# A change to a kernel

A Trainium2 kernel in Tile for eight cores. Each change is traced through the code before it is run; then its result is given, and at the end why.

## The inputs

From the reference program:

~~~python
D_MODEL = 1024
BATCH = 1
SEQ = 512
DEPTH = 2
ATT_HEAD_DIM = 64
ATT_DIM = D_MODEL // 2
ATT_HEADS = ATT_DIM // ATT_HEAD_DIM
Q_BLOCK = 128
CONV_DIM = D_MODEL // 2
CONV_WIDTH = 3
POOL_WINDOWS = (2, 4, 8, 16)
N_POOL_GROUPS = len(POOL_WINDOWS)
POOL_DIM = D_MODEL // 2
POOL_GROUP_DIM = POOL_DIM // N_POOL_GROUPS
N_BRANCHES = 3
BRANCH_DIM = D_MODEL // 2
IN_COLS = 3 * ATT_DIM + 3 * CONV_DIM + POOL_DIM + N_BRANCHES * D_MODEL
PEER_HEADS = 8
N_KEYS = 128
N_EXPERTS = N_KEYS * N_KEYS
PEER_QUERY_DIM = 256
PEER_HALF_DIM = PEER_QUERY_DIM // 2
PEER_TOPK = 16
PEER_TOKEN_CHUNK = 128
PLE_DIM = 256
RMS_EPS = 1e-6
kernel_name = "hybrid_stickbreak_conv_pool_peer"
_drawn_inputs = setup_float32
def setup_float32(seed: int = 0) -> dict:
    key = jax.random.key(0)
    ks = jax.random.split(key, 20)
    def nrm(k, shape, scale):
        return jax.random.normal(k, shape, jnp.float32) * scale
    return {
        "x": nrm(ks[0], (BATCH, SEQ, D_MODEL), 1.0),
        "p": nrm(ks[1], (DEPTH, BATCH, SEQ, PLE_DIM), 1.0),
        "norm_mix": 1.0 + nrm(ks[2], (DEPTH, D_MODEL), 0.02),
        "w_in": nrm(ks[3], (DEPTH, D_MODEL, IN_COLS), D_MODEL ** -0.5),
        "q_norm": 1.0 + nrm(ks[4], (DEPTH, ATT_HEAD_DIM), 0.02),
        "k_norm": 1.0 + nrm(ks[5], (DEPTH, ATT_HEAD_DIM), 0.02),
        "conv_w": nrm(ks[6], (DEPTH, CONV_WIDTH, CONV_DIM), CONV_WIDTH ** -0.5),
        "pool_w": nrm(ks[7], (DEPTH, N_POOL_GROUPS, POOL_GROUP_DIM, POOL_GROUP_DIM), POOL_GROUP_DIM ** -0.5),
        "pool_scale": 1.0 + nrm(ks[8], (DEPTH, POOL_DIM), 0.02),
        "w_branch": nrm(ks[9], (DEPTH, N_BRANCHES, BRANCH_DIM, D_MODEL), BRANCH_DIM ** -0.5),
        "w_out": nrm(ks[10], (DEPTH, D_MODEL, D_MODEL), D_MODEL ** -0.5),
        "norm_ffn": 1.0 + nrm(ks[11], (DEPTH, D_MODEL), 0.02),
        "w_query": nrm(ks[12], (DEPTH, D_MODEL, PEER_HEADS * PEER_QUERY_DIM), D_MODEL ** -0.5),
        "sub_keys": nrm(ks[13], (DEPTH, PEER_HEADS, 2, N_KEYS, PEER_HALF_DIM), PEER_HALF_DIM ** -0.5),
        "expert_u": nrm(ks[14], (DEPTH, N_EXPERTS, D_MODEL), D_MODEL ** -0.5),
        "expert_v": nrm(ks[15], (DEPTH, N_EXPERTS, D_MODEL), PEER_HEADS ** -0.5),
        "norm_ple": 1.0 + nrm(ks[16], (DEPTH, D_MODEL), 0.02),
        "w_ple_gate": nrm(ks[17], (DEPTH, D_MODEL, D_MODEL), D_MODEL ** -0.5),
        "w_ple_proj": nrm(ks[18], (DEPTH, PLE_DIM, D_MODEL), PLE_DIM ** -0.5),
    }
def setup_float32(seed=0):
    import zlib
    import numpy as np
    out = dict(_drawn_inputs(seed))
    spreads = {}
    factors = {'q_norm': 4.365, 'k_norm': 4.07, 'pool_scale': 2.696, 'norm_ple': 32.829}
    for name, (base, spread) in spreads.items():
        noise = np.random.default_rng([zlib.crc32(name.encode()), seed]).standard_normal(out[name].shape)
        drawn = base * np.exp(spread * noise) if base else spread * noise
        out[name] = __import__('jax').numpy.asarray(drawn.astype(out[name].dtype))
    for name, factor in factors.items():
        out[name] = (out[name] * factor).astype(out[name].dtype)
    return out
def setup_inputs():
    return {k: jnp.asarray(v).astype(jnp.bfloat16) for k, v in setup_float32(0).items()}
~~~

## The kernel

This version passes the check below. Parts that the changes do not touch are left out, as marked.

~~~python
import numpy as np
import ml_dtypes
import concourse.bass as bass
import concourse.tile as tile
from concourse import mybir
F32 = mybir.dt.float32
BF = mybir.dt.bfloat16
F16 = mybir.dt.float16
I32 = mybir.dt.int32
ACT = mybir.ActivationFunctionType
ALU = mybir.AluOpType
GROUP = [list(range(8))]
CORES = ("core_a", "core_b", "hbm")
EPS = 1e-6
KEY_SCALE = 8000.0
KEY_TOP = 129500.0
KEY_FLOOR = 1500.0
def input_shard_spec():
    return {
        "conv_w": (None, None, CORES),
        "pool_w": (None, ("core_a", "core_b"), None, "hbm"),
        "pool_scale": (None, CORES),
        "expert_u": (None, CORES, None),
        "expert_v": (None, CORES, None),
        "w_branch": (None, None, None, CORES),
        "sub_keys": (None, CORES, None, None, None),
        "w_query": (None, None, CORES),
    }
def _consts():
# ... lines 30 to 34 left out
    c["mask"] = (p[:, None] < p[None, :]).astype(np.float64)
    c["blk"] = (p[:, None] // 64 == p[None, :] // 64) / 64.0
    c["iota"] = np.broadcast_to(np.repeat(p, 8)[None, :], (128, 1024)).astype(np.float64)
    off, cols, n = {}, [], 0
    for k, v in c.items():
        off[k] = (n, v.shape[1])
        cols.append(v)
        n += v.shape[1]
    f16 = np.concatenate(cols, axis=1).astype(np.float16)
    bf = np.concatenate([c["ident"], np.ones((128, 128)) / 1024.0], axis=1).astype(ml_dtypes.bfloat16)
    i32 = np.broadcast_to(p, (128, 128)).astype(np.int32).copy()
    core = np.zeros((8, 516), np.float32)
    for r in range(8):
        g = r // 2
        win = (2, 4, 8, 16)[g]
        core[r, 0:4] = [1.0 if i <= g else 0.0 for i in range(4)]
        core[r, 4:] = 1.0 / np.minimum(np.arange(512) + 1, win)
    return f16, off, bf, i32, core
def kernel(tc: tile.TileContext, ins: dict, outs: list) -> None:
    nc = tc.nc
    V, A, G, PE, SP = nc.vector, nc.scalar, nc.gpsimd, nc.tensor, nc.sync
# ... lines 56 to 59 left out
    d_i32 = nc.inline_tensor(i32c, name="c_i32")
    d_core = nc.inline_tensor(corec, name="c_core")
    pid = nc.sync.partition_id()
    with tc.sbuf_pool(name="w", bufs=1) as W, tc.psum_pool(name="ps", bufs=1) as P:
        def psum(shape, u, dt=F32):
            return P.tile(shape, dt, name=f"c{u}", tag=f"c{u}", bufs=2)
        def psum_big(shape, dt=F32):
            return P.tile(shape, dt, name="hv", tag="hv", bufs=2)
        def psum_fill(shape, dt=F32):
            return P.tile(shape, dt, name="fl", tag="fl", bufs=2)
        def tmp(shape, dt, name, bufs=1):
            return W.tile(shape, dt, name=name, tag=name, bufs=bufs)
        x4 = []
        for t in range(4):
            x = W.tile([128, 1024], BF, name=f"x{t}", tag=f"ut{12 + t}")
            SP.dma_start(out=x[:], in_=ins["x"][0, t * 128 : t * 128 + 128, :])
            x4.append(x)
        cbf = W.tile([128, 256], BF, name="cbf")
        A.dma_start(out=cbf[:], in_=d_bf[:, :])
        identb, mean = cbf[:, 0:128], cbf[:, 128:256]
        cf = W.tile([128, f16c.shape[1]], F16, name="cf")
        A.dma_start(out=cf[:, 0:128], in_=d_f16[:, 0:128])
        smn = W.tile([48, 128], BF, name="smn")
# ... lines 83 to 85 left out
        sm = W.tile([10, 128], BF, name="sm")
        G.memset(sm[:], 0.0)
        G.dma_start(out=sm[0:2, 0:64], in_=ins["q_norm"][:, :])
        G.dma_start(out=sm[0:2, 64:128], in_=ins["k_norm"][:, :])
        G.dma_start(out=sm[2:8, 0:64], in_=ins["conv_w"][:, :, :].rearrange("l j c -> (l j) c"))
        G.dma_start(out=sm[8:10, 0:64], in_=ins["pool_scale"][:, :])
        G.dma_start(out=cf[:, 128:], in_=d_f16[:, 128:])
        C = {k: cf[:, a : a + n] for k, (a, n) in off.items()}
        iota = C["iota"].rearrange("p (i t) -> p i t", t=8)
        epst = W.tile([128, 3], F32, name="epst")
# ... lines 96 to 98 left out
        def transposed(src, n, name):
            ps = psum_fill([128, n], BF)
            PE.transpose(ps[:], src[:], identb[0:n, 0:n])
            t = W.tile([128, n], F32, name=name)
            V.tensor_copy(t[:], ps[:])
            return t
        smt = transposed(smn, 48, "smt")
        def newton(x, n):
            a = tmp([128, n], F32, f"na{n}", 2)
            r = tmp([128, n], F32, f"nr{n}", 2)
            V.tensor_scalar(r[:].bitcast(I32), x[:].bitcast(I32), -0.5, float(0x5F3759DF), ALU.mult, ALU.add)
            for _ in range(2):
                V.scalar_tensor_tensor(a[:], x[:], -0.5, r[:], ALU.mult, ALU.mult)
                V.tensor_tensor(a[:], a[:], r[:], ALU.mult)
                V.scalar_tensor_tensor(r[:], a[:], 1.5, r[:], ALU.add, ALU.mult)
            return r
        def first_norm(u):
            ss = tmp([128, 2], F32, "ss", 2)
            for t in range(2):
                sq = W.tile([128, 1024], BF, name="xsq", tag=f"ut{8 + u * 2 + t}")
                xt = x4[u * 2 + t]
                if t:
                    V.scalar_tensor_tensor(sq[:], xt[:], 1.0, xt[:], ALU.mult, ALU.mult, accum_out=ss[:, t : t + 1])
                else:
                    A.activation(sq[:], xt[:], ACT.Square, accum_out=ss[:, t : t + 1])
            x = tmp([128, 2], F32, "rx2", 2)
            V.tensor_scalar(x[:], ss[:], 1.0 / 1024.0, EPS, ALU.mult, ALU.add)
            r = newton(x, 2)
            X = W.tile([128, 8, 8, 32], F16, name=f"X{u}", tag=f"X{u}")
            for t in range(2):
                xn = W.tile([128, 1024], F16, name="xnat", tag=f"ut{4 + u * 2 + t}")
                V.tensor_scalar(xn[:], x4[u * 2 + t][:], r[:, t : t + 1], None, ALU.mult)
                pt = psum_big([128, 8, 128], F16)
                for m in range(8):
                    PE.transpose(pt[:, m, :], xn[:, m * 128 : m * 128 + 128], C["ident"])
                if t:
                    for m in range(8):
                        A.activation(
                            X[:, 4:8, m, :], pt[:, m, :].rearrange("p (r j) -> p r j", r=4), ACT.Copy, scale=smt[:, m : m + 1]
                        )
                else:
                    V.tensor_tensor(
                        X[:, 0:4, :, :].rearrange("p r m j -> p m r j"),
                        pt[:].rearrange("p m (r j) -> p m r j", r=4),
                        smt[:, 0:8].unsqueeze(2).unsqueeze(3).to_broadcast([128, 8, 4, 32]),
                        ALU.mult,
                    )
            return X
        def load_own():
            w["xs"] = []
            for u in range(2):
                xs = W.tile([32, 1024], BF, name=f"xs{u}", tag="ex", bufs=2)
                SP.dma_start(out=xs[:], in_=ins["x"][0, bass.ds(pid * 32 + u * 256, 32), :])
                w["xs"].append(xs)
        def own_tokens():
            h = []
            for u in range(2):
                xs = w["xs"][u]
                pst = psum_big([128, 8, 32], BF)
                for m in range(8):
                    PE.transpose(pst[:, m, :], xs[:, m * 128 : m * 128 + 128], identb[0:32, 0:32])
                t = W.tile([128, 8, 32], F32, name=f"h{u}")
                V.tensor_copy(t[:], pst[:])
                h.append(t)
            return h
        def rms(which, l, u):
            o = which * 16 + l * 8
            sq = tmp([128, 8, 32], BF, "sq", 2)
            A.activation(sq[:], h[u][:], ACT.Square)
            hg = tmp([128, 8, 32], F32, "hg", 2)
            G.tensor_tensor(hg[:], h[u][:], smt[:, o : o + 8].unsqueeze(2).to_broadcast([128, 8, 32]), ALU.mult)
            ms = psum([128, 32], u)
            for m in range(8):
                PE.matmul(ms[:], lhsT=mean, rhs=sq[:, m, :], start=(m == 0), stop=(m == 7))
            x = tmp([128, 32], F32, "rx", 2)
            V.tensor_scalar(x[:], ms[:], EPS, None, ALU.add)
            r = newton(x, 32)
            xn = tmp([128, 8, 32], F16, "xn", 2)
            V.tensor_tensor(xn[:], hg[:], r[:].unsqueeze(1).to_broadcast([128, 8, 32]), ALU.mult)
            return xn
        def exchange(dst, src, u, **pattern):
            with tc.collective(
                replica_groups=GROUP, shared_outs=[dst[0]], sems=1, stream=f"u{u}"
            ) as cc:
                n = cc.remote_dma_broadcast_einops(dst[1], src, remote_sem=cc.sems[0], **pattern)
                cc.wait_inc(cc.sems[0], n or 16, acquire=[dst[0]])
        def allgather(xn, u):
            X = W.tile([128, 8, 8, 32], F16, name=f"X{u}", tag=f"X{u}")
            exchange((X[:], X[:]), xn[:], u, repeat="R p m t -> S p R m t")
            return X
        def v3(ap):
            return ap.rearrange("p (r j) -> p r j", r=8)
        def pace(first, behind):
            tc.add_manual_dep(
                first.ins, behind.ins.name, mybir.DependencyInfo(mybir.DependencyClass.Sync, mybir.DependencyReason.DATA),
                reason="pace",
            )
        def tables(name, behind):
            with tc.issue_after(behind.ins):
                A.preload_act_table_set(name)
        def load_in(l, behind=None):
            w = {}
            w["win"] = win = W.tile([128, 8, 7, 128], BF, name="win", tag="win")
            wv = ins["w_in"][l, :, :].rearrange("(m p) n -> p m n", p=128)
            for i in (0, 1, 2, 3, 4, 5):
                if i == 2 and l == 0:
                    SP.dma_start(out=cc_[:], in_=d_core[bass.ds(pid, 1), :].to_broadcast([128, 516]))
                t, o = ((0, 0), (0, 64), (1, 0), (1, 64), (2, 0), (2, 64))[i]
                d = SP.dma_start(out=win[:, :, t, o : o + 64], in_=wv[:, :, bass.ds(pid * 64 + i * 512, 64)])
                if behind:
                    pace(d, behind)
                if i > 1:
                    load_branch(l, w, (i - 2,))
            SP.dma_start(out=win[:, :, 3, :], in_=wv[:, :, bass.ds((pid >> 1) * 128 + 3072, 128)])
            for b in range(3):
                SP.dma_start(out=win[:, :, 4 + b, :], in_=wv[:, :, bass.ds(pid * 128 + 3584 + b * 1024, 128)])
                load_branch(l, w, (4 + b,))
            load_branch(l, w, (7,))
            w["pw"] = pw = W.tile([128, 64], BF, name="pw", tag="pw")
            SP.dma_start(out=pw[:], in_=ins["pool_w"][l, 0, :, :])
            return w
        def load_branch(l, w, rs):
            if "wb" not in w:
                w["wb"] = W.tile([128, 3, 4, 128], BF, name="wb", tag="wb")
            for r in rs:
                for b in range(3):
                    SP.dma_start(
                        out=w["wb"][r * 16 : r * 16 + 16, b, :, :],
                        in_=ins["w_branch"][l, b, r * 64 : r * 64 + 64, :].rearrange("(k p) d -> p k d", p=16),
                    )
        def load_query(l, w):
            w["wq"] = wq = W.tile([128, 8, 256], BF, name="wq", tag="wq")
            SP.dma_start(out=wq[:], in_=ins["w_query"][l, :, :].rearrange("(k p) n -> p k n", p=128))
            w["skn"] = skn = W.tile([128, 2, 128], BF, name="skn", tag="skn")
            SP.dma_start(out=skn[:], in_=ins["sub_keys"][l, 0, :, :, :].rearrange("t k c -> k t c"))
        def load_embed(l, w):
            for u in range(2):
                w[f"pn{u}"] = pn = W.tile([32, 256], BF, name=f"pn{u}", tag=f"pn{u}")
                SP.dma_start(out=pn[:], in_=ins["p"][l, 0, bass.ds(pid * 32 + u * 256, 32), :])
            w["wpp"] = wpp = W.tile([128, 2, 1024], BF, name="wpp", tag="wpp")
            SP.dma_start(out=wpp[:], in_=ins["w_ple_proj"][l, :, :].rearrange("(k p) n -> p k n", p=128))
        def load_wo(l, w):
            if l == 0:
                wo = W.tile([128, 8, 1024], BF, name="wo", tag="wo")
                halves = [wo[:, 0:4, :], wo[:, 4:8, :]]
            else:
                halves = [W.tile([128, 4, 1024], BF, name=f"wo{i}", tag=f"GR{i}")[:] for i in range(2)]
            w["wo"] = halves
            for i in range(2):
                SP.dma_start(
                    out=halves[i], in_=ins["w_out"][l, i * 512 : i * 512 + 512, :].rearrange("(k p) n -> p k n", p=128)
                )
        def mixer(l, u, w, st):
            win = w["win"]
            X = allgather(rms(0, l, u), u) if l else first_norm(u)
            yield
            def proj(ps, t):
                for m in range(8):
                    st["mm"] = PE.matmul(v3(ps), lhsT=win[:, m, t, :], rhs=X[:, :, m, :], start=(m == 0), stop=(m == 7))
            pqk = psum([128, 2, 256], u)
            proj(pqk[:, 0, :], 0)
            st["gate"] = st["mm"]
            sqk = tmp([128, 256], F16, "sqk")
            A.activation(sqk[:], pqk[:, 0, :], ACT.Square)
            PE.matmul(pqk[:, 1, :], lhsT=C["blk"], rhs=sqk[:], start=True, stop=True)
            rk = tmp([128, 256], F32, "rk")
            A.activation(rk[:], pqk[:, 1, :], ACT.Ln, bias=epst[:, 0:1])
            A.activation(rk[:], rk[:], ACT.Exp, scale=-0.5)
            qT = tmp([64, 256], F16, "qT")
            kT = tmp([64, 256], F16, f"kT{u}")
            V.scalar_tensor_tensor(qT[:], pqk[0:64, 0, :], smq[0:64, l : l + 1], rk[0:64, :], ALU.mult, ALU.mult)
            V.scalar_tensor_tensor(
                kT[:], pqk[64:128, 0, :], smq[64:128, l : l + 1], rk[64:128, :], ALU.mult, ALU.mult
            )
            pvc = psum([128, 256], u)
            proj(pvc[:], 1)
            vT = tmp([64, 256], F16, "vT")
            A.copy(vT[:], pvc[0:64, :])
            cb = tmp([64, 256], F32, "cb")
            A.copy(cb[:], pvc[64:128, :])
            pv = psum([128, 2, 64], u, F16)
            for t in range(2):
                PE.transpose(pv[:, t, :], vT[:, t * 128 : t * 128 + 128], C["ident"][0:64, 0:64])
            vn = tmp([128, 2, 64], F16, f"vn{u}")
            V.tensor_copy(vn[:], pv[:])
            st[f"kT{u}"], st[f"vn{u}"] = kT, vn
            BRs = tmp([64, 3, 256], F16, "BRs", 2)
            pcc = psum_fill([128, 256])
            proj(pcc[:], 2)
            cu = tmp([64, 256], F32, "cu")
            A.copy(cu[:], pcc[64:128, :])
            tcv = tmp([64, 258], F32, f"tcv{u}")
            if u == 0:
                G.memset(tcv[:, 0:2], 0.0)
            else:
                V.tensor_copy(tcv[:, 0:2], st["tcv"][:, 256:258])
            st["tcv"] = tcv
            V.tensor_tensor(tcv[:, 2:258], pcc[0:64, :], cu[:], ALU.mult)
            cw = 2 + 3 * l
            yc = tmp([64, 256], F32, "yc")
            V.tensor_scalar(yc[:], tcv[:, 0:256], smq[0:64, cw : cw + 1], None, ALU.mult)
            V.scalar_tensor_tensor(yc[:], tcv[:, 1:257], smq[0:64, cw + 1 : cw + 2], yc[:], ALU.mult, ALU.add)
            V.scalar_tensor_tensor(yc[:], tcv[:, 2:258], smq[0:64, cw + 2 : cw + 3], yc[:], ALU.mult, ALU.add)
            V.tensor_tensor(BRs[:, 1, :], yc[:], cb[:], ALU.mult)
            ppu = psum_fill([128, 256])
            proj(ppu[:], 3)
            sA = tmp([128, 272], F32, f"sA{u}")
            if u == 0:
                G.memset(sA[:, 0:16], 0.0)
            else:
                V.tensor_copy(sA[:, 0:16], st["sA"][:, 256:272])
            st["sA"] = sA
            A.copy(sA[:, 16:272], ppu[:])
            sB = tmp([128, 272], F32, "sB")
            sC = tmp([128, 272], F32, "sC")
            cur, nxt, lo = sA, sB, 0
            for i in range(4):
                d = 1 << i
                lo += d
                V.scalar_tensor_tensor(
                    nxt[:, lo:272], cur[:, lo - d : 272 - d], cc_[:, i : i + 1], cur[:, lo:272], ALU.mult, ALU.add
                )
                cur, nxt = nxt, (sC if nxt is sB else sB)
            V.tensor_tensor(nxt[:, 16:272], cur[:, 16:272], cc_[:, 4 + u * 256 : 260 + u * 256], ALU.mult)
            pl = tmp([128, 256], F16, "pl")
            V.tensor_tensor(pl[:], nxt[:, 16:272], sA[:, 16:272], ALU.subtract)
            ppl = psum([128, 256], u)
            PE.matmul(ppl[0:64, :], lhsT=w["pw"][:], rhs=pl[:], start=True, stop=True)
            A.activation(BRs[:, 2, :], ppl[0:64, :], ACT.Copy, scale=smq[0:64, 8 + l : 9 + l])
            mask2 = C["mask"].unsqueeze(1).to_broadcast([128, 2, 128])
            def diag(ap):
                return ap[:, 0:384].rearrange("p (b q) -> p b q", b=3)[:, 0:3:2, :]
            banks = []
            for kind in ("tri", "low")[: u + 1]:
                n = 384 if kind == "tri" else 512
                src = st[f"kT{u if kind == 'tri' else 0}"]
                z = psum([128, 512], u)
                PE.matmul(z[:, 0:256], lhsT=src[:, 0:128], rhs=qT[:], start=True, stop=True)
                if kind == "tri":
                    PE.matmul(z[:, 256:384], lhsT=src[:, 128:256], rhs=qT[:, 128:256], start=False, stop=True, skip_group_check=True)
                else:
                    PE.matmul(z[:, 256:512], lhsT=src[:, 128:256], rhs=qT[:], start=False, stop=True, skip_group_check=True)
                e = W.tile([128, 512], F32, name="e", tag="tm", bufs=3)
# ... lines 342 to 355 left out
            for kind, n, z, sf, s16 in banks:
                def acc(o, lhsT, rhs, stop=False):
                    PE.matmul(o, lhsT=lhsT, rhs=rhs, start=False, stop=stop, skip_group_check=True)
                acc(z[:, 0:n], C["ntri"], s16[:, 0:n])
# ... lines 360 to 367 left out
                ag = W.tile([128, 512], F32, name="ag", tag="tm", bufs=3)
# ... lines 369 to 376 left out
                if kind == "tri":
                    PE.matmul(
                        po[0:64, 128:256], lhsT=vk[:, 1, :], rhs=wt[:, 256:384], start=False, stop=last, skip_group_check=True
                    )
                else:
                    PE.matmul(
                        po[0:64, :], lhsT=vk[:, 1, :], rhs=wt[:, 256:512], start=False, stop=last, skip_group_check=True
                    )
                first = False
            st[f"att{u}"] = V.tensor_copy(BRs[:, 0, :], po[0:64, :])
            BR = tmp([128, 4, 3, 256], F16, "BR")
            exchange(
                (BR[:], BR[:].rearrange("p k b t -> p k (b t)")), BRs[:].rearrange("p b t -> p (b t)"), u,
                repeat="R (k p) f -> S (R p) k f", sizes={"p": 16},
            )
            yield
            GT = tmp([128, 3, 256], F16, "GT")
            pg = psum_fill([128, 2, 256])
            for j in range(2):
                proj(pg[:, j, :], 4 + j)
            ge = tmp([128, 3, 256], F32, "ge")
            V.tensor_scalar(ge[:, 0:2, :], pg[:], -1.0, 40.0, ALU.mult, ALU.min)
# ... lines 399 to 403 left out
            A.activation(ge[:], ge[:], ACT.Ln, bias=epst[:, 2:3])
            st["exp"] = A.activation(GT[:], ge[:], ACT.Exp, scale=-1.0)
            yield
            tb = tmp([128, 3, 256], F16, "tb")
            for js in ((1, 2), (0,)):
                pb = psum([128, 2, 256], u)
                for jj, j in enumerate(js):
                    for k in range(4):
                        st["mm"] = PE.matmul(pb[:, jj, :], lhsT=w["wb"][:, j, k, :], rhs=BR[:, k, j, :], start=(k == 0), stop=(k == 3))
                a, b = js[0], js[-1] + 1
                V.tensor_tensor(tb[:, a:b, :], GT[:, a:b, :], pb[:, 0 : b - a, :], ALU.mult)
            mx = tmp([128, 256], F16, "mx")
            V.tensor_tensor(mx[:], tb[:, 1, :], tb[:, 2, :], ALU.add)
            V.tensor_tensor(mx[:], mx[:], tb[:, 0, :], ALU.add)
            MX = tmp([128, 8, 32], F16, "MX", 2)
            exchange((MX[:], MX[:]), v3(mx[:]), u, rearrange="R p S f -> S p R f")
            yield
            ph = psum([128, 8, 32], u)
            for m in range(8):
                for k in range(8):
# ... lines 424 to 429 left out
        def route(l, u, w, st):
            xn = rms(1, l, u)
            X = allgather(xn, u)
# ... lines 433 to 449 left out
            E = tmp([128, 2, 2, 128], F32, "E")
# ... lines 451 to 454 left out
            VI = tmp([128, 2, 2, 2, 16], F32, "VI")
# ... lines 456 to 471 left out
            CV = tmp([128, 4, 54], F32, "CV")
# ... lines 473 to 493 left out
            TK = tmp([128, 2, 16], F32, "TK")
# ... lines 495 to 501 left out
            TI = tmp([128, 3, 2, 16], I32, "TI")
# ... lines 503 to 506 left out
            TF = tmp([128, 2, 3, 16], F16, "TF")
# ... lines 508 to 525 left out
            IC = tmp([128, 3, 32], F16, "IC", 2)
            exchange((IC[:], IC[:]), v3(St[:]), u, rearrange="R (k p) S f -> S (R p) k f", sizes={"p": 16})
            yield
            if u == 0:
                st["Gs"] = W.tile([128, 2, 128, 32], F16, name="Gs", tag="wo")
# ... lines 531 to 549 left out
            GR = tmp([128, 8, 16, 32], F16, f"GR{u}")
# ... lines 551 to 556 left out
        def load_up(l, st, groups, behind=None):
            for g in groups:
                if l == 0:
                    un = W.tile([128, 4, 1024], BF, name=f"un{g}", tag=("GR0", "GR1", "HA0", "HA1")[g])[:]
                elif g < 2:
                    un = W.tile([128, 4, 1024], BF, name=f"un{g}", tag=("HA0", "HA1")[g])[:]
                else:
                    if g == 2:
                        st["un2"] = W.tile([128, 2, 4, 1024], BF, name="un2", tag="wo")
                    un = st["un2"][:, g - 2]
                d = SP.dma_start(
                    out=un, in_=ins["expert_u"][l, g * 512 : g * 512 + 512, :].rearrange("(i p) d -> p i d", p=128)
                )
                if behind:
                    pace(d, behind)
                st.setdefault("un", []).append(un)
        def experts_up(l, st, g):
            UT = st.setdefault("UT", [])
            for i in range(g * 4, g * 4 + 4):
                un = st["un"][i // 4][:, i % 4, :]
                ut = W.tile([128, 8, 128], BF, name=f"ut{i}", tag=f"ut{i}")
                pt = psum_big([128, 8, 128], BF)
                with tc.issue_after(st["mm"].ins):
                    for m in range(8):
                        PE.transpose(pt[:, m, :], un[:, m * 128 : m * 128 + 128], identb)
                if i % 2:
                    A.copy(ut[:], pt[:])
                else:
                    V.tensor_copy(ut[:], pt[:])
                UT.append(ut)
        def hidden(l, u, st):
            X, GR, UT = st[f"X{u}"], st[f"GR{u}"], st["UT"]
            HA = tmp([128, 16, 256], F16, f"HA{u}")
            for ip in range(8):
                ph = psum_big([128, 2, 256])
                for ii in range(2):
                    for m in range(8):
                        PE.matmul(
                            v3(ph[:, ii, :]), lhsT=UT[ip * 2 + ii][:, m, :], rhs=X[:, :, m, :], start=(m == 0), stop=(m == 7)
                        )
                st["act"] = A.activation(HA[:, ip * 2 : ip * 2 + 2, :], ph[:], ACT.Gelu_apprx_tanh)
            st[f"HA{u}"] = HA
        def masked(u, st):
            HA, GR = st[f"HA{u}"], st[f"GR{u}"]
            for ip in range(8):
                hv = HA[:, ip * 2 : ip * 2 + 2, :].rearrange("p i (r j) -> p i r j", r=8)
                V.tensor_tensor(
                    hv, hv, GR[:, :, ip * 2 : ip * 2 + 2, :].rearrange("p r i j -> p i r j"), ALU.mult
                )
        def load_down(l, w):
            Vt = []
            for i in range(16):
                t = W.tile([128, 1024], BF, name=f"vt{i}", tag=f"ut{i}")
# ... lines 610 to 612 left out
            w["wpg"] = wpg = W.tile([128, 8, 1024], BF, name="wpg", tag="wo")
# ... lines 614 to 618 left out
        def experts_down(l, u, w, st):
            HA = st[f"HA{u}"]
            RS = W.tile([128, 8, 8, 32], F16, name="RS", tag="ex", bufs=2)
            for mh in range(2):
                pv = [(psum_fill if mh and not u else psum_big)([128, 2, 256]) for _ in range(2)]
                for i in range(16):
                    for mm in range(4):
                        m = mh * 4 + mm
                        PE.matmul(
                            pv[mm // 2][:, mm % 2, :], lhsT=w["Vt"][i][:, m * 128 : m * 128 + 128], rhs=HA[:, i, :],
                            start=(i == 0 and mm % 2 == 0), stop=(i == 15), skip_group_check=True,
                        )
                for q in range(2):
                    m = mh * 4 + q * 2
                    A.copy(
                        RS[:, :, m : m + 2, :].rearrange("p s m j -> p m s j"),
                        pv[q][:].rearrange("p m (s j) -> p m s j", s=8),
                    )
            Y = W.tile([128, 8, 8, 32], F16, name="Y", tag="ex", bufs=2)
            exchange(
                (Y[:], Y[:].rearrange("p r m j -> p r (m j)")), RS[:].rearrange("p s m j -> p s (m j)"), u,
                rearrange="R p S f -> S p R f",
            )
            py = psum([128, 8, 32], u)
            for r in range(8):
                PE.matmul(py[:], lhsT=C["ident"], rhs=Y[:, r], start=(r == 0), stop=(r == 7))
            st[f"sum{u}"] = V.tensor_tensor(h[u][:], h[u][:], py[:], ALU.add)
        def embed(l, u, w):
            xn = rms(2, l, u)
            pT = tmp([128, 2, 32], BF, "pT")
            ppt = psum([128, 2, 32], u, BF)
            for k in range(2):
                PE.transpose(ppt[:, k, :], w[f"pn{u}"][:, k * 128 : k * 128 + 128], identb[0:32, 0:32])
            V.tensor_copy(pT[:], ppt[:])
            pp = psum([128, 2, 8, 32], u)
            for m in range(8):
                for k in range(2):
                    PE.matmul(
                        pp[:, 0, m, :], lhsT=w["wpp"][:, k, m * 128 : m * 128 + 128], rhs=pT[:, k, :], start=(k == 0), stop=(k == 1)
                    )
            ps = tmp([128, 8, 32], F32, "pps")
            A.activation(ps[:], pp[:, 0], ACT.Copy, scale=0.5 if l else 1.0)
            for m in range(8):
                for k in range(8):
                    PE.matmul(
                        pp[:, 1, m, :], lhsT=w["wpg"][:, k, m * 128 : m * 128 + 128], rhs=xn[:, k, :], start=(k == 0), stop=(k == 7)
                    )
            tg = tmp([128, 8, 32], F32, "tg")
            if l == 0:
                V.tensor_scalar(tg[:], pp[:, 1], -1.0, 40.0, ALU.mult, ALU.min)
                A.activation(tg[:], tg[:], ACT.Exp)
                A.activation(tg[:], tg[:], ACT.Ln, bias=epst[:, 2:3])
                A.activation(tg[:], tg[:], ACT.Exp, scale=-1.0)
                V.tensor_tensor(tg[:], tg[:], ps[:], ALU.mult)
            else:
                A.activation(tg[:], pp[:, 1], ACT.Tanh, scale=0.5)
                V.scalar_tensor_tensor(tg[:], tg[:], 1.0, ps[:], ALU.add, ALU.mult)
            V.tensor_tensor(h[u][:], h[u][:], tg[:], ALU.add)
        def keys(w, st):
            st["skT"] = skT = tmp([128, 2, 128], BF, "skT")
            pk = psum([128, 2, 128], 0, BF)
            for t in range(2):
                PE.transpose(pk[:, t, :], w["skn"][:, t, :], identb)
            V.tensor_copy(skT[:], pk[:])
        cc_ = W.tile([128, 516], F32, name="cc_")
        w = load_in(0)
        ci = W.tile([128, 128], I32, name="ci")
        G.dma_start(out=ci[:], in_=d_i32[:, :])
        def store(u):
            hb = tmp([128, 8, 32], BF, "sq", 2)
            V.tensor_copy(hb[:], h[u][:])
            pf = psum([128, 2, 128], u, BF)
            for q in range(4):
                for mm in range(2):
                    PE.transpose(pf[q * 32 : q * 32 + 32, mm, :], hb[:, q * 2 + mm, :], identb, tile_position=(0, q * 32))
            ob = tmp([128, 256], BF, "ob", 2)
            V.tensor_copy(ob[:], pf[:].rearrange("p m d -> p (m d)"))
            AL = W.tile([128, 8, 256], BF, name=f"AL{u}", tag=f"X{u}")
            exchange((AL[:], AL[:]), ob[:], u, repeat="R p d -> S p R d")
            for q in range(4):
                SP.dma_start(
                    out=out[0, u * 256 : u * 256 + 256, q * 256 : q * 256 + 256].rearrange("(r j) d -> j r d", j=32),
                    in_=AL[q * 32 : q * 32 + 32, :, :],
                )
        st = {}
        mix = [mixer(0, u, w, st) for u in range(2)]
        next(mix[0])
        next(mix[1])
        smq = transposed(sm, 10, "smq")
        V.tensor_scalar(smq[0:64, 0:2], smq[0:64, 0:2], 0.125, None, ALU.mult)
        load_up(0, st, (0,))
        load_query(0, w)
        load_wo(0, w)
        load_up(0, st, (1,))
        load_own()
        next(mix[0])
        load_up(0, st, (2, 3), st["att0"])
        for l in range(2):
            rt = [route(l, u, w, st) for u in range(2)]
            if l == 0:
                next(mix[1])
                next(mix[0])
                next(mix[0])
            else:
                next(mix[0])
                next(mix[0])
                next(mix[1])
                load_up(1, st, (2, 3), st["gate"])
            load_embed(l, w)
            next(mix[1])
            tables("gelu_apprx_tanh_and_others", st["exp"])
            experts_up(l, st, 0)
            if l == 0:
                h = own_tokens()
            next(mix[0])
            experts_up(l, st, 1)
            next(rt[0])
            next(mix[1])
            experts_up(l, st, 2)
            next(mix[1])
            experts_up(l, st, 3)
            next(rt[1])
            keys(w, st)
            next(rt[0])
            next(rt[0])
            next(rt[1])
            next(rt[1])
            hidden(l, 0, st)
            if l == 0:
                wn, sn = load_in(1, st["act"]), {}
                load_query(1, wn)
            hidden(l, 1, st)
# ... lines 751 to 758 left out
            experts_down(l, 0, w, st)
            embed(l, 0, w)
            if l == 0:
                next(mix[0])
                next(mix[0])
                load_up(1, sn, (0,))
            else:
                store(0)
            experts_down(l, 1, w, st)
            embed(l, 1, w)
            if l == 0:
                load_up(1, sn, (1,), st["sum1"])
                next(mix[1])
                w, st = wn, sn
            else:
                store(1)
~~~

## The check

Each version is built for the chip and then run in the instruction-level simulator with its race detector on. The run must end, and the outputs must be finite and agree with the reference within bounds. A version can fail by a data race, a semaphore race, a deadlock, NaN or inf, wrong values, a read of memory that it has not written, or a refusal by the build. The simulator fills memory that was never written with NaN and refuses most reads of bytes that still belong to an earlier tile. Tile gives a tile its slot at its first write; tiles of one tag take their slots in the order in which the code first writes them, while other ready work may be reordered; a deadlock over slots is found when the kernel is built.

## Change 1, to the kernel above

~~~diff
--- before.py
+++ after.py
@@ -1,3 +1,4 @@
+import contextlib
 import numpy as np
 import ml_dtypes
 import concourse.bass as bass
@@ -117,7 +118,7 @@
             for t in range(2):
                 sq = W.tile([128, 1024], BF, name="xsq", tag=f"ut{8 + u * 2 + t}")
                 xt = x4[u * 2 + t]
-                if t:
+                if t and not u:
                     V.scalar_tensor_tensor(sq[:], xt[:], 1.0, xt[:], ALU.mult, ALU.mult, accum_out=ss[:, t : t + 1])
                 else:
                     A.activation(sq[:], xt[:], ACT.Square, accum_out=ss[:, t : t + 1])
@@ -131,14 +132,14 @@
                 pt = psum_big([128, 8, 128], F16)
                 for m in range(8):
                     PE.transpose(pt[:, m, :], xn[:, m * 128 : m * 128 + 128], C["ident"])
-                if t:
+                if t and not u:
                     for m in range(8):
                         A.activation(
                             X[:, 4:8, m, :], pt[:, m, :].rearrange("p (r j) -> p r j", r=4), ACT.Copy, scale=smt[:, m : m + 1]
                         )
                 else:
                     V.tensor_tensor(
-                        X[:, 0:4, :, :].rearrange("p r m j -> p m r j"),
+                        X[:, t * 4 : t * 4 + 4, :, :].rearrange("p r m j -> p m r j"),
                         pt[:].rearrange("p m (r j) -> p m r j", r=4),
                         smt[:, 0:8].unsqueeze(2).unsqueeze(3).to_broadcast([128, 8, 4, 32]),
                         ALU.mult,
@@ -209,13 +210,13 @@
                     pace(d, behind)
                 if i > 1:
                     load_branch(l, w, (i - 2,))
+            w["pw"] = pw = W.tile([128, 64], BF, name="pw", tag="pw")
+            SP.dma_start(out=pw[:], in_=ins["pool_w"][l, 0, :, :])
             SP.dma_start(out=win[:, :, 3, :], in_=wv[:, :, bass.ds((pid >> 1) * 128 + 3072, 128)])
             for b in range(3):
                 SP.dma_start(out=win[:, :, 4 + b, :], in_=wv[:, :, bass.ds(pid * 128 + 3584 + b * 1024, 128)])
                 load_branch(l, w, (4 + b,))
             load_branch(l, w, (7,))
-            w["pw"] = pw = W.tile([128, 64], BF, name="pw", tag="pw")
-            SP.dma_start(out=pw[:], in_=ins["pool_w"][l, 0, :, :])
             return w
         def load_branch(l, w, rs):
             if "wb" not in w:
@@ -237,7 +238,7 @@
                 SP.dma_start(out=pn[:], in_=ins["p"][l, 0, bass.ds(pid * 32 + u * 256, 32), :])
             w["wpp"] = wpp = W.tile([128, 2, 1024], BF, name="wpp", tag="wpp")
             SP.dma_start(out=wpp[:], in_=ins["w_ple_proj"][l, :, :].rearrange("(k p) n -> p k n", p=128))
-        def load_wo(l, w):
+        def load_wo(l, w, behind=None):
             if l == 0:
                 wo = W.tile([128, 8, 1024], BF, name="wo", tag="wo")
                 halves = [wo[:, 0:4, :], wo[:, 4:8, :]]
@@ -245,16 +246,22 @@
                 halves = [W.tile([128, 4, 1024], BF, name=f"wo{i}", tag=f"GR{i}")[:] for i in range(2)]
             w["wo"] = halves
             for i in range(2):
-                SP.dma_start(
+                d = SP.dma_start(
                     out=halves[i], in_=ins["w_out"][l, i * 512 : i * 512 + 512, :].rearrange("(k p) n -> p k n", p=128)
                 )
+                if behind:
+                    pace(d, behind)
         def mixer(l, u, w, st):
             win = w["win"]
             X = allgather(rms(0, l, u), u) if l else first_norm(u)
             yield
             def proj(ps, t):
-                for m in range(8):
-                    st["mm"] = PE.matmul(v3(ps), lhsT=win[:, m, t, :], rhs=X[:, :, m, :], start=(m == 0), stop=(m == 7))
+                with tc.issue_after(st["pe"].ins) if "pe" in st else contextlib.nullcontext():
+                    for m in range(8):
+                        mm = PE.matmul(v3(ps), lhsT=win[:, m, t, :], rhs=X[:, :, m, :], start=(m == 0), stop=(m == 7))
+                st["mm"] = mm
+                return mm
+            L = V if l else G
             pqk = psum([128, 2, 256], u)
             proj(pqk[:, 0, :], 0)
             st["gate"] = st["mm"]
@@ -282,7 +289,6 @@
             vn = tmp([128, 2, 64], F16, f"vn{u}")
             V.tensor_copy(vn[:], pv[:])
             st[f"kT{u}"], st[f"vn{u}"] = kT, vn
-            BRs = tmp([64, 3, 256], F16, "BRs", 2)
             pcc = psum_fill([128, 256])
             proj(pcc[:], 2)
             cu = tmp([64, 256], F32, "cu")
@@ -294,37 +300,18 @@
                 V.tensor_copy(tcv[:, 0:2], st["tcv"][:, 256:258])
             st["tcv"] = tcv
             V.tensor_tensor(tcv[:, 2:258], pcc[0:64, :], cu[:], ALU.mult)
-            cw = 2 + 3 * l
-            yc = tmp([64, 256], F32, "yc")
-            V.tensor_scalar(yc[:], tcv[:, 0:256], smq[0:64, cw : cw + 1], None, ALU.mult)
-            V.scalar_tensor_tensor(yc[:], tcv[:, 1:257], smq[0:64, cw + 1 : cw + 2], yc[:], ALU.mult, ALU.add)
-            V.scalar_tensor_tensor(yc[:], tcv[:, 2:258], smq[0:64, cw + 2 : cw + 3], yc[:], ALU.mult, ALU.add)
-            V.tensor_tensor(BRs[:, 1, :], yc[:], cb[:], ALU.mult)
             ppu = psum_fill([128, 256])
             proj(ppu[:], 3)
             sA = tmp([128, 272], F32, f"sA{u}")
             if u == 0:
                 G.memset(sA[:, 0:16], 0.0)
             else:
-                V.tensor_copy(sA[:, 0:16], st["sA"][:, 256:272])
+                L.tensor_copy(sA[:, 0:16], st["sA"][:, 256:272])
             st["sA"] = sA
             A.copy(sA[:, 16:272], ppu[:])
-            sB = tmp([128, 272], F32, "sB")
-            sC = tmp([128, 272], F32, "sC")
-            cur, nxt, lo = sA, sB, 0
-            for i in range(4):
-                d = 1 << i
-                lo += d
-                V.scalar_tensor_tensor(
-                    nxt[:, lo:272], cur[:, lo - d : 272 - d], cc_[:, i : i + 1], cur[:, lo:272], ALU.mult, ALU.add
-                )
-                cur, nxt = nxt, (sC if nxt is sB else sB)
-            V.tensor_tensor(nxt[:, 16:272], cur[:, 16:272], cc_[:, 4 + u * 256 : 260 + u * 256], ALU.mult)
-            pl = tmp([128, 256], F16, "pl")
-            V.tensor_tensor(pl[:], nxt[:, 16:272], sA[:, 16:272], ALU.subtract)
-            ppl = psum([128, 256], u)
-            PE.matmul(ppl[0:64, :], lhsT=w["pw"][:], rhs=pl[:], start=True, stop=True)
-            A.activation(BRs[:, 2, :], ppl[0:64, :], ACT.Copy, scale=smq[0:64, 8 + l : 9 + l])
+            st["pe"] = st["mm"]
+            yield
+            BRs = tmp([64, 3, 256], F16, "BRs", 2)
             mask2 = C["mask"].unsqueeze(1).to_broadcast([128, 2, 128])
             def diag(ap):
                 return ap[:, 0:384].rearrange("p (b q) -> p b q", b=3)[:, 0:3:2, :]
@@ -384,6 +371,29 @@
                     )
                 first = False
             st[f"att{u}"] = V.tensor_copy(BRs[:, 0, :], po[0:64, :])
+            cw = 2 + 3 * l
+            yc = tmp([64, 256], F32, "yc")
+            V.tensor_scalar(yc[:], tcv[:, 0:256], smq[0:64, cw : cw + 1], None, ALU.mult)
+            V.scalar_tensor_tensor(yc[:], tcv[:, 1:257], smq[0:64, cw + 1 : cw + 2], yc[:], ALU.mult, ALU.add)
+            V.scalar_tensor_tensor(yc[:], tcv[:, 2:258], smq[0:64, cw + 2 : cw + 3], yc[:], ALU.mult, ALU.add)
+            V.tensor_tensor(BRs[:, 1, :], yc[:], cb[:], ALU.mult)
+            sB = tmp([128, 272], F32, "sB")
+            sC = tmp([128, 272], F32, "sC")
+            cur, nxt, lo = sA, sB, 0
+            for i in range(4):
+                d = 1 << i
+                lo += d
+                L.scalar_tensor_tensor(
+                    nxt[:, lo:272], cur[:, lo - d : 272 - d], cc_[:, i : i + 1], cur[:, lo:272], ALU.mult, ALU.add
+                )
+                cur, nxt = nxt, (sC if nxt is sB else sB)
+            L.tensor_tensor(nxt[:, 16:272], cur[:, 16:272], cc_[:, 4 + u * 256 : 260 + u * 256], ALU.mult)
+            pl = tmp([128, 256], F16, "pl")
+            L.tensor_tensor(pl[:], nxt[:, 16:272], sA[:, 16:272], ALU.subtract)
+            ppl = psum([128, 256], u)
+            PE.matmul(ppl[0:64, :], lhsT=w["pw"][:], rhs=pl[:], start=True, stop=True)
+            A.activation(BRs[:, 2, :], ppl[0:64, :], ACT.Copy, scale=smq[0:64, 8 + l : 9 + l])
+            yield
             BR = tmp([128, 4, 3, 256], F16, "BR")
             exchange(
                 (BR[:], BR[:].rearrange("p k b t -> p k (b t)")), BRs[:].rearrange("p b t -> p (b t)"), u,
@@ -409,7 +419,8 @@
                 pb = psum([128, 2, 256], u)
                 for jj, j in enumerate(js):
                     for k in range(4):
-                        st["mm"] = PE.matmul(pb[:, jj, :], lhsT=w["wb"][:, j, k, :], rhs=BR[:, k, j, :], start=(k == 0), stop=(k == 3))
+                        st["pe"] = st["mm"] = mm = PE.matmul(pb[:, jj, :], lhsT=w["wb"][:, j, k, :], rhs=BR[:, k, j, :], start=(k == 0), stop=(k == 3))
+                        st.setdefault(f"branch{u}", mm)
                 a, b = js[0], js[-1] + 1
                 V.tensor_tensor(tb[:, a:b, :], GT[:, a:b, :], pb[:, 0 : b - a, :], ALU.mult)
             mx = tmp([128, 256], F16, "mx")
@@ -594,7 +605,17 @@
                         PE.matmul(
                             v3(ph[:, ii, :]), lhsT=UT[ip * 2 + ii][:, m, :], rhs=X[:, :, m, :], start=(m == 0), stop=(m == 7)
                         )
-                st["act"] = A.activation(HA[:, ip * 2 : ip * 2 + 2, :], ph[:], ACT.Gelu_apprx_tanh)
+                if l and not u:
+                    if ip % 2:
+                        A.copy(HA[:, ip * 2 : ip * 2 + 2, :], ph[:])
+                    else:
+                        V.tensor_copy(HA[:, ip * 2 : ip * 2 + 2, :], ph[:])
+                else:
+                    st["act"] = A.activation(HA[:, ip * 2 : ip * 2 + 2, :], ph[:], ACT.Gelu_apprx_tanh)
+            if l and not u:
+                with tc.issue_after(st["exp"].ins):
+                    for ip in range(0, 16, 4):
+                        A.activation(HA[:, ip : ip + 4, :], HA[:, ip : ip + 4, :], ACT.Gelu_apprx_tanh)
             st[f"HA{u}"] = HA
         def masked(u, st):
             HA, GR = st[f"HA{u}"], st[f"GR{u}"]
@@ -660,7 +681,7 @@
             A.activation(ps[:], pp[:, 0], ACT.Copy, scale=0.5 if l else 1.0)
             for m in range(8):
                 for k in range(8):
-                    PE.matmul(
+                    mm = PE.matmul(
                         pp[:, 1, m, :], lhsT=w["wpg"][:, k, m * 128 : m * 128 + 128], rhs=xn[:, k, :], start=(k == 0), stop=(k == 7)
                     )
             tg = tmp([128, 8, 32], F32, "tg")
@@ -674,6 +695,7 @@
                 A.activation(tg[:], pp[:, 1], ACT.Tanh, scale=0.5)
                 V.scalar_tensor_tensor(tg[:], tg[:], 1.0, ps[:], ALU.add, ALU.mult)
             V.tensor_tensor(h[u][:], h[u][:], tg[:], ALU.add)
+            return mm
         def keys(w, st):
             st["skT"] = skT = tmp([128, 2, 128], BF, "skT")
             pk = psum([128, 2, 128], 0, BF)
@@ -706,38 +728,53 @@
         next(mix[1])
         smq = transposed(sm, 10, "smq")
         V.tensor_scalar(smq[0:64, 0:2], smq[0:64, 0:2], 0.125, None, ALU.mult)
+        load_own()
         load_up(0, st, (0,))
         load_query(0, w)
-        load_wo(0, w)
-        load_up(0, st, (1,))
-        load_own()
         next(mix[0])
-        load_up(0, st, (2, 3), st["att0"])
+        next(mix[1])
+        next(mix[0])
+        next(mix[1])
+        next(mix[0])
         for l in range(2):
             rt = [route(l, u, w, st) for u in range(2)]
+            next(mix[0])
             if l == 0:
-                next(mix[1])
                 next(mix[0])
+                load_wo(0, w, st["branch0"])
+                load_up(0, st, (1, 2, 3), st["branch0"])
+                load_embed(0, w)
+                next(mix[1])
+                experts_up(l, st, 0)
+                next(mix[1])
+                tables("gelu_apprx_tanh_and_others", st["exp"])
+                h = own_tokens()
                 next(mix[0])
+                next(rt[0])
+                experts_up(l, st, 1)
+                next(mix[1])
+                experts_up(l, st, 2)
+                next(mix[1])
+                next(rt[1])
+                experts_up(l, st, 3)
             else:
+                load_up(1, st, (2, 3), st["gate2"])
+                load_embed(1, w)
+                experts_up(l, st, 0)
                 next(mix[0])
+                experts_up(l, st, 1)
                 next(mix[0])
-                next(mix[1])
-                load_up(1, st, (2, 3), st["gate"])
-            load_embed(l, w)
-            next(mix[1])
-            tables("gelu_apprx_tanh_and_others", st["exp"])
-            experts_up(l, st, 0)
-            if l == 0:
-                h = own_tokens()
-            next(mix[0])
-            experts_up(l, st, 1)
-            next(rt[0])
-            next(mix[1])
-            experts_up(l, st, 2)
-            next(mix[1])
-            experts_up(l, st, 3)
-            next(rt[1])
+                next(rt[0])
+                experts_up(l, st, 2)
+                next(mix[1])
+                experts_up(l, st, 3)
+                next(mix[1])
+                next(mix[1])
+                next(mix[1])
+                tables("gelu_apprx_tanh_and_others", st["exp"])
+                next(mix[1])
+                next(mix[1])
+                next(rt[1])
             keys(w, st)
             next(rt[0])
             next(rt[0])
@@ -765,9 +802,12 @@
             else:
                 store(0)
             experts_down(l, 1, w, st)
-            embed(l, 1, w)
             if l == 0:
+                next(mix[0])
+                next(mix[0])
                 load_up(1, sn, (1,), st["sum1"])
+            sn["gate2"] = embed(l, 1, w)
+            if l == 0:
                 next(mix[1])
                 w, st = wn, sn
             else:
~~~

### Trace

1. The hunks in order.
 - `import contextlib`.
 - `first_norm`: engine choice for u=1, t=1, and the slice `X[:, t * 4 : t * 4 + 4]`.
 - `load_in`: the `pw` load moves earlier.
 - `load_wo`: optional pace (tags `wo`, `GR0/1`).
 - `proj`: orders its matmuls after `st["pe"]`; `L = V if l else G`.
 - `mixer`: a yield after the four projections; conv and pool move behind attention, then another yield before the BR exchange.
 - Branch matmuls set `st["pe"]` and `branch{u}`.
 - `hidden`: layer 1, u=0 copies PSUM to `HA0`, then gelu in place.
 - `embed` returns its last matmul.
 - The driver order changes for both layers.

2. `first_norm`. For u=0 the t=0 slice is X[:, 0:4] on V and the t=1 slice X[:, 4:8] on A. For u=1 both go through V, t=1 now writing 4:8. `pt` is [128,8,128], viewed as p m 4 32, which matches the destination p m r j of 8×4×32. Square with `accum_out=ss[:, 1:2]` on A has the form t=0 already uses. All eight r rows are written for both u.

3. Are generator steps consumed correctly? The new yields are: 1 X, 2 projections, 3 branches, 4 BR exchange, 5 GT, 6 MX exchange, 7 the end. The old driver made five calls per mixer with four printed yields, so the fifth lies in the omitted tail.
 - Layer 0, mix[0]: 1; then 2, 3, 4 before the loop; 5 at loop entry, 6 before `load_wo`, 7 after `own_tokens`.
 - Layer 0, mix[1]: 1, 2, 3; 4 and 5 around `experts_up(…, 0)`; 6 and 7 after `rt[0]`.
 - Layer 1, mix[0]: two calls after `embed(0,0)`, two after `experts_down(0,1)`, one at loop entry, two in the else branch.
 - Layer 1, mix[1]: one at the end of layer 0, then six.
 Seven each, so no StopIteration.

4. Names. `branch0` is set in stage 6 of mix[0], before `load_wo(0, w, st["branch0"])`. `exp` exists before both `tables` calls and before `hidden(1,0)`. `gate2` is stored in `sn`, which becomes `st`, before `load_up(1, st, (2, 3), st["gate2"])`; in layer 1 `sn` still exists. `sum1` is set by `experts_down(0,1)` before its use. `h` is set before stage 7 and before `rt[0]`. `w["wo"]` is loaded before stage 7. `st["un"]` is appended 0, 1, 2, 3 in both layers.

5. Layer 0 now runs mix[0] stage 2, mix[1] stage 2, mix[0] stage 3. `qT` and `cb` have `bufs=1` and are read in stage 3. Does the second `qT` deadlock? Its first write must wait for the z matmuls of u=0, later in code. Those need kT0, qT0 and a c0 bank. The second `cb` waits for `V.tensor_tensor(BRs[:, 1, :], yc[:], cb[:], ALU.mult)` of u=0, which needs tcv0, smq and cb0. Neither printed reader depends on stage 2 of u=1.

6. Following the banks held meanwhile: c1 holds pqk1 and pvc1. pqk1 is freed after qT1 and kT1 are written, pvc1 after vT and cb1, so pv1 waits for the u=0 z matmuls only. pcc1 and ppu1 use `fl` behind pcc0 and ppu0, whose readers are cu0, tcv0 and sA0. pcc1 is drained by cu1 and tcv1, ppu1 by sA1; none needs qT1 or cb1. If the unseen `po` were in `fl`, it would follow ppu1 and still get its slot. Ready work may be reordered, so stage 3 of u=0 can pass the blocked writes.

7. Could the new `issue_after` edges close that cycle? They bind projections of u=1 behind the last projection of u=0, and gate projections of u=0 behind projection 3 of u=1. Stage 3 uses plain `PE.matmul`, without such an edge. Gate projections of u=1 come after the branch matmuls of u=0. Every edge points to earlier code, and the only forward waits are those of step 5. No cycle.

8. Other single-slot tiles: kT0/kT1, vn0/vn1, tcv0/tcv1 and sA0/sA1 have separate tags, so u=1's `low` bank finds kT0 alive. yc, sB, sC and pl are born and read inside stage 3. BRs has two slots for its two crossing tiles. GT0 is read in stage 6 of mix[0] before GT1 is written; BR0 likewise before BR1.

9. Is pool work legal on G? Operands are sA, sB, sC, cc_ and pl, all SBUF; no PSUM, and `A.copy(sA[:, 16:272], ppu[:])` stays on A. The Trainium skill bars GPSIMD from PSUM only as memory. It does not say whether `scalar_tensor_tensor` exists on that engine, so this is a residual build risk. The in-partition accesses stay on each core's own 16 partitions, and Tile tracks them besides.

10. Pool ranges: i=0 writes sB[1:272], i=1 sC[3:272] reading sB from 1, i=2 sB[7:272], i=3 sC[15:272]. The division reads sC[16:272], all written. sA[0:16] comes from memset or `L.tensor_copy`.

11. Large slots. Layer 0: `wo` is read in stage 7 of both mixers before Gs takes that tag; un1 in GR1 and un2, un3 in HA0, HA1 are transposed before `hidden`. Layer 1: un2 takes `wo` after wpg's last reader, the `gate2` matmul; both halves are read by `experts_up` 2 and 3 before the later `rt[0]` calls write Gs. Layer 1 `wo` in GR0/GR1 is read by mix[1] stage 7, before those calls too. HA1's early reuse for un1 follows `experts_down(0,1)`. Parts of `route` are left out; the printed Gs follows the IC yield.

12. `hidden(1,0)`: eight copies cover HA[0:16], four gelus take four rows each. Copies are PSUM fp32 to SBUF fp16, legal on A and V; pre-activations rounded to fp16 cost little beside bf16 data. Tile orders copy, gelu and `masked` by data. `st["act"]` is paced on only in layer 0, where it is still set.

13. X tags: mixer X0 is last read in stage 5, before route's X0; in layer 1, X1 is read in stages 2 and 5, before `rt[1]`. Exchanges on each stream keep one program order on all cores. The SP loads paced on branch0 and sum1 wait for instructions whose exchanges precede them in code.

14. No fault is established. The riskiest new access is the second `qT`/`cb` write across `bufs=1`; it closes because the u=0 z matmuls and `yc*cb` need nothing from u=1's stage 2. GPSIMD's acceptance of `scalar_tensor_tensor` and the hidden attention lines remain as risks. A pass is forecast.

Verdict before the run: it passes the check (chance of passing: 77 in 100).

### Result

The version was refused by the build.

~~~text
ValueError: I-437: Engine Pool is invalid for TensorScalarPtr instruction. Must be DVE. A scalar_tensor_tensor runs only on the Vector engine (DVE), and the compiler refuses the program. Use nc.vector.scalar_tensor_tensor
~~~

## Trying a fix

The message refuses a `TensorScalarPtr` instruction on engine Pool and names `scalar_tensor_tensor`, which must be on DVE. Step 9 left exactly this open. Change 1 adds `L = V if l else G`, so in layer 0 `L.scalar_tensor_tensor(` names Pool: four window sums in each of two mixers, eight refused instructions. Layer 1 gets V. A repair that keeps this call must give it to `nc.vector` in both layers, with the same operands. The other calls through `L` are one `tensor_copy` and two `tensor_tensor`, of kinds that Pool has; they and the moved order stay. No other printed `scalar_tensor_tensor` is on G. Replacing `L` as a whole would also withdraw those three calls, which are not at fault.

~~~diff
--- before.py
+++ after.py
@@ -384,5 +384,5 @@
                 d = 1 << i
                 lo += d
-                L.scalar_tensor_tensor(
+                V.scalar_tensor_tensor(
                     nxt[:, lo:272], cur[:, lo - d : 272 - d], cc_[:, i : i + 1], cur[:, lo:272], ALU.mult, ALU.add
                 )
~~~

No printed `scalar_tensor_tensor` can reach Pool any more, so this refusal closes. The arithmetic and tiles are unchanged. Layer 0 gains crossings between V and G through sA, sC, sB and pl, which Tile orders by data; no slot or byte is added. The remaining risk is a second fault the early refusal hid: the crossing of the two mixers over `qT` and `cb`, or the new load order. A pass is more likely than not. Chance of passing: 79 in 100.

The patched version passed the check.

The pass confirms that the engine of this one call was the fault and that the build hid no second failure behind it; the patched version was not run on a chip. The patch cures the fault for the check. It gives up part of the change: the layer-0 ladder goes back to Vector, while the `L.tensor_copy` and both `L.tensor_tensor` lines stay on GpSimd. No further place needs mending, and no run tested the other hunks alone. The try was wrong to count `pl` among the new crossings between V and G: in layer 0 `L.tensor_tensor(pl[:], ...)` still writes it on G and a `PE.matmul` reads it, so only `sA`, `sB` and `sC` cross.

## Why change 1 failed

The rule comes from the build: an instruction must be one that its engine accepts, wherever its operands lie, and this one belongs to Vector alone. Before the change the ladder was written as `V.scalar_tensor_tensor(` for both layers, so the engine named in that call was the whole protection. Sound SBUF operands and sound tile order could not replace it.

On a chip. The build refuses this version, so no program exists and nothing reaches a chip.

The trace in hindsight. Step 9 stopped short. It asked "Is pool work legal on G?" and checked where the operands lie, which answers the PSUM rule and the hazard between cores but not whether the engine takes the instruction. It left that as "a residual build risk", and step 14 forecast a pass. The right line was reached and not followed to a verdict. Step 14 also ranked the second `qT`/`cb` write above the call that the build refused.

The code gave a hint, not a proof. In the printed parts of the passing kernel every `scalar_tensor_tensor` is on `V`, while `G` does `memset`, `dma_start` and `tensor_tensor`. Change 1 is the first to put that operation on `G`. The ban itself comes from the message.

The patched version keeps the new order of generator steps, the single-slot tiles and the paced loads. Its pass therefore bears out the seven calls of step 3 and the conclusion of steps 5 to 8 that the slots do not deadlock, which the refusal alone had left open.

To carry over. When a change moves a call from one engine to another, check that the new engine accepts the instruction itself, not only where its operands lie: by this build's message `scalar_tensor_tensor` is DVE only.
